# A change to a kernel

A Trainium2 kernel in Tile for eight cores. Each change is traced through the code before it is run; then its result is given, and at the end why.

## The inputs

From the reference program:

~~~python
D_MODEL = 1024
BATCH = 1
SEQ = 1024
DEPTH = 1
GRID_W = 64
N_HEADS_A = 8
HEAD_DIM = 64
W_ATTN = N_HEADS_A * HEAD_DIM
WIN_H = 8
WIN_W = 16
N_BLOCKS_B = 8
BLOCK_W = 64
W_LRU = N_BLOCKS_B * BLOCK_W
CONV_W = 4
C_LRU = 8.0
SPLITS = (W_ATTN, W_ATTN, W_ATTN, W_ATTN, W_LRU, W_LRU, D_MODEL, D_MODEL)
D_IN = sum(SPLITS)
ALPHA = (2 * DEPTH) ** 0.25
BETA = (8 * DEPTH) ** -0.25
LN_EPS = 1e-5
kernel_name = "hybrid_natten_rglru_deepnorm_encoder"
_drawn_inputs = setup_float32
def setup_float32(seed: int = 0) -> dict:
    key = jax.random.key(0)
    ks = jax.random.split(key, 16)
    f32 = jnp.float32
    D = D_MODEL
    x = jax.random.normal(ks[0], (BATCH, SEQ, D), f32)
    emb_ln_g = 1.0 + 0.01 * jax.random.normal(ks[1], (D,), f32)
    emb_ln_b = 0.01 * jax.random.normal(ks[2], (D,), f32)
    w_in = jax.random.normal(ks[3], (DEPTH, D, D_IN), f32) * D ** -0.5
    rpb = 0.1 * jax.random.normal(ks[4], (DEPTH, N_HEADS_A, 2 * WIN_H - 1, 2 * WIN_W - 1), f32)
    conv_w = jax.random.normal(ks[5], (DEPTH, CONV_W, W_LRU), f32) * CONV_W ** -0.5
    conv_b = 0.01 * jax.random.normal(ks[6], (DEPTH, W_LRU), f32)
    lru_gate_w = jax.random.normal(ks[7], (DEPTH, 2, 2, N_BLOCKS_B, BLOCK_W, BLOCK_W), f32) * BLOCK_W ** -0.5
    lru_gate_b = 0.01 * jax.random.normal(ks[8], (DEPTH, 2, 2, N_BLOCKS_B, BLOCK_W), f32)
    a_c = jax.random.uniform(ks[9], (DEPTH, 2, W_LRU), f32, 0.9, 0.999)
    a_base = a_c ** (1.0 / C_LRU)
    lru_lambda = jnp.log(a_base) - jnp.log1p(-a_base)
    w_branch_attn = jax.random.normal(ks[10], (DEPTH, W_ATTN, D), f32) * (W_ATTN ** -0.5) * BETA
    w_branch_lru = jax.random.normal(ks[11], (DEPTH, W_LRU, D), f32) * (W_LRU ** -0.5) * BETA
    b_merge = 0.01 * jax.random.normal(ks[12], (DEPTH, 2, D), f32)
    w_out = jax.random.normal(ks[13], (DEPTH, D, D), f32) * (D ** -0.5) * BETA
    ln_g = 1.0 + 0.01 * jax.random.normal(ks[14], (DEPTH, D), f32)
    ln_b = 0.01 * jax.random.normal(ks[15], (DEPTH, D), f32)
    return {"x": x, "emb_ln_g": emb_ln_g, "emb_ln_b": emb_ln_b, "w_in": w_in, "rpb": rpb,
            "conv_w": conv_w, "conv_b": conv_b, "lru_gate_w": lru_gate_w, "lru_gate_b": lru_gate_b,
            "lru_lambda": lru_lambda, "w_branch_attn": w_branch_attn, "w_branch_lru": w_branch_lru,
            "b_merge": b_merge, "w_out": w_out, "ln_g": ln_g, "ln_b": ln_b}
def setup_float32(seed=0):
    import zlib
    import numpy as np
    out = dict(_drawn_inputs(seed))
    spreads = {}
    factors = {'emb_ln_g': 5.257,
     'emb_ln_b': 4.091,
     'rpb': 8.0,
     'conv_b': 5.943,
     'lru_gate_b': 64.0,
     'w_branch_attn': 3.997,
     'b_merge': 35.963,
     'ln_g': 33.115,
     'ln_b': 32.956}
    for name, (base, spread) in spreads.items():
        noise = np.random.default_rng([zlib.crc32(name.encode()), seed]).standard_normal(out[name].shape)
        drawn = base * np.exp(spread * noise) if base else spread * noise
        out[name] = __import__('jax').numpy.asarray(drawn.astype(out[name].dtype))
    for name, factor in factors.items():
        out[name] = (out[name] * factor).astype(out[name].dtype)
    return out
def setup_inputs():
    return {k: jnp.asarray(v).astype(jnp.bfloat16) for k, v in setup_float32(0).items()}
~~~

## The kernel

This version passes the check below. Lines that stand in the diff are not repeated here, as marked.

~~~python
import contextlib
import math
import ml_dtypes
import numpy as np
import concourse.bass as bass
import concourse.tile as tile
from concourse import mybir
from concourse.replica_groups import get_cc_xor_peer_info
F32 = mybir.dt.float32
BF = mybir.dt.bfloat16
ACT = mybir.ActivationFunctionType
OP = mybir.AluOpType
# ... lines 13 to 19 stand in the diff
    return {
        "rpb": (None, S8, None, None),
        "conv_w": (None, None, S8),
        "conv_b": (None, S8),
        "lru_gate_w": (None, None, None, S8, None, None),
        "lru_gate_b": (None, None, None, S8, None),
        "lru_lambda": (None, None, S8),
    }
def _mask_tables():
    rows, cols = 16, 64
    rs = np.clip(np.arange(rows) - 4, 0, 8)
    cs = np.clip(np.arange(cols) - 8, 0, 48)
    q = np.zeros((64, rows, cols), np.float32)
    k = np.zeros((64, rows, cols), np.float32)
    for a in range(9):
        q[a] = (rs == a)[:, None]
        kr = np.arange(rows)
        k[a] = np.where((kr >= a) & (kr < a + 8), 0.0, BIG)[:, None]
    for a in range(49):
        q[9 + a] = (cs == a)[None, :]
        kc = np.arange(cols)
        k[9 + a] = np.where((kc >= a) & (kc < a + 16), 0.0, BIG)[None, :]
    q = q.reshape(64, 2, 8, 4, 16)[:, :, ::-1, :, ::-1].transpose(0, 1, 3, 2, 4)
    return np.ascontiguousarray(q.reshape(64, 1024)).astype(ml_dtypes.bfloat16), k.reshape(64, 1024).astype(ml_dtypes.bfloat16)
def _route(arm, r, xor):
    p = get_cc_xor_peer_info(arm.logical, xor)
    return r ^ xor, p.peer_pid, p.peer_routing_id, p.peer_dma_mask
def _split_masks(routes):
    far = [i for i, t in enumerate(routes) if t[3] != 0xFFFF]
    near = [i for i, t in enumerate(routes) if t[3] == 0xFFFF]
    used = 0
    masks = [0] * len(routes)
    for i in far + near:
        n = 0
        for e in range(16):
            if n < 2 and (routes[i][3] >> e) & 1 and not (used >> e) & 1:
                masks[i] |= 1 << e
                used |= 1 << e
                n += 1
        assert n == 2
    return masks
def _ap(t, offset, dims):
    return bass.AP(t, offset, dims)
def kernel(tc, ins, outs):
    nc = tc.nc
# ... lines 65 to 265 stand in the diff
        la = T("la", [128, 1024], F32)
        lq = T("lq", [128, 1024], F32)
# ... lines 268 to 292 stand in the diff
            nc.scalar.activation(lm[:, sl], lm[:, sl], ACT.Ln, bias=epsc[:, 2:3])
            nc.scalar.activation(lm[:, sl], lm[:, sl], ACT.Exp, scale=0.5, bias=epsc[:, 3:4])
            if c == 0:
                nc.vector.memset(lm[:, 0:1], 0.5)
            nc.vector.tensor_tensor(ti[:, sl], ti[:, sl], lm[:, sl], OP.mult)
            init = 0.0 if c == 0 else hl[:, 0:1]
            nc.vector.tensor_tensor_scan(hh[:, sl], la[:, sl], ti[:, sl], init, OP.mult, OP.add)
            if c == 0:
                nc.vector.tensor_copy(hl[:], hh[:, 511:512])
        yt = T("yt", [128, 1024])
        def lru_y(hf):
            sl = HS[hf]
            ps = pm.tile([64, 512], F32, name="mm")
# ... lines 306 to 373 stand in the diff
            sm = wk.tile([128, 1], F32, name="sm")
            nc.scalar.activation(p[:], ps[:], ACT.Exp, bias=mx[:], accum_out=sm[:])
# ... lines 376 to 386 stand in the diff
            for g in range(4):
# ... lines 388 to 417 stand in the diff
            for arm in tc.SwitchCoreId([mybir.EngineType.Pool], n=128):
                r = arm.logical % 8
                routes = [_route(arm, r, xr) for xr in range(8)]
                masks = _split_masks(routes)
                cc.remote_dma_fused([
                    bass.RemoteDMATransfer(dma_engine_mask=m, src=yt[:, dst * 128:(dst + 1) * 128],
                                           dst=bass.Dst(yr[:, r, :], rid=rid, pnc=pnc, write_sem=recv.sem))
                    for (dst, pnc, rid, _), m in zip(routes, masks)])
            cc.wait_inc(recv, 16, acquire=[yr[:]])
        mT = T("mT", [128, 8, 128])
        for hb2 in range(2):
            pa = pm.tile([128, 4, 128], F32, name="mm")
            pb = pm.tile([128, 4, 128], F32, name="mm")
            for m in range(4):
                mc = hb2 * 4 + m
                for r in range(8):
                    nc.tensor.matmul(pb[:, m, :], wab[0:64, r, mc * 128:(mc + 1) * 128], yr[0:64, r, :], start=(r == 0), stop=(r == 7))
                    nc.tensor.matmul(pa[:, m, :], wab[64:128, r, mc * 128:(mc + 1) * 128], yr[64:128, r, :], start=(r == 0), stop=(r == 7))
            t1 = wk.tile([128, 4, 128], F32, name="t1")
            t2 = wk.tile([128, 4, 128], F32, name="t2")
            nc.vector.tensor_tensor(t1[:], pa[:], sg[:, hb2 * 4:hb2 * 4 + 4, :], OP.mult)
            nc.vector.tensor_tensor(t2[:], pb[:], sg[:, 8 + hb2 * 4:12 + hb2 * 4, :], OP.mult)
            nc.vector.tensor_tensor(mT[:, hb2 * 4:hb2 * 4 + 4, :], t1[:], t2[:], OP.add)
        fin = T("fin", [128, 1024])
        pos = []
        st2 = T("st2", [128, 2, 6], F32)
        for n in range(2):
            ps = pm.tile([128, 512], F32, name="mm")
            for k in range(4):
                kc = n * 4 + k
                nc.tensor.matmul(ps[:, k * 128:(k + 1) * 128], ho[:, kc, :], ident[:], start=(k == 0), stop=False, skip_group_check=True)
            for k in range(8):
                nc.tensor.matmul(ps[:], mT[:, k, :], wo[:, k, n * 512:(n + 1) * 512], start=False, stop=(k == 7), skip_group_check=True)
            nc.vector.bn_stats(st2[:, n, :], ps[:])
            pos.append(ps)
        mv2 = T("mv2", [128, 2], F32)
        nc.vector.bn_aggr(mv2[:], st2[:].rearrange("p a b -> p (a b)"))
        rs2 = T("rs2", [128, 1], F32)
        nc.scalar.activation(rs2[:], mv2[:, 1:2], ACT.Ln, bias=epsc[:, 1:2])
        nc.scalar.activation(rs2[:], rs2[:], ACT.Exp, scale=-0.5)
        tn = T("tn", [128, 1024], F32)
        for n in range(2):
            nc.vector.scalar_tensor_tensor(tn[:, HS[n]], pos[n][:], mv2[:, 0:1], lngb[:, 0, HS[n]], OP.subtract, OP.mult)
        for n in range(2):
            nc.vector.scalar_tensor_tensor(fin[:, HS[n]], tn[:, HS[n]], rs2[:], lngb[:, 1, HS[n]], OP.mult, OP.add)
        ga = xall
        with tc.collective(replica_groups=GROUPS, shared_outs=[ga[:]], sems=4) as cc:
            for arm in tc.SwitchCoreId([mybir.EngineType.Pool], n=128):
                r = arm.logical % 8
                if r == 0:
                    cc.wait_entry_barrier(synchronizes=[ga[:]])
                    for n in range(2):
                        cc.wait_inc(cc.sems[2 * n], 3 * 16, acquire=[ga[:, 1:4, HS[n]]])
                        cc.wait_inc(cc.sems[2 * n + 1], 4 * 8, acquire=[ga[:, 4:8, HS[n]]])
                else:
                    _, pnc, rid, mask = _route(arm, r, r)
                    for n in range(2):
                        cc.remote_dma(ga[:, r, HS[n]], fin[:, HS[n]], remote_sem=cc.sems[2 * n + (r >= 4)], pid=pnc, routing_id=rid, dma_engine_mask=mask)
        o3 = out[0].rearrange("(r p) f -> p r f", p=128)
        for arm in tc.SwitchCoreId([mybir.EngineType.SP], n=128):
            if arm.logical % 8 == 0:
                nc.sync.dma_start(o3[:, 0, :], fin[:])
                for n in range(2):
                    nc.sync.dma_start(o3[:, 1:4, HS[n]], ga[:, 1:4, HS[n]])
                    nc.sync.dma_start(o3[:, 4:8, HS[n]], ga[:, 4:8, HS[n]])
~~~

## The check

Each version is built for the chip and then run in the instruction-level simulator with its race detector on. The run must end, and the outputs must be finite and agree with the reference within bounds. A version can fail by a data race, a semaphore race, a deadlock, NaN or inf, wrong values, a read of memory that it has not written, or a refusal by the build. The simulator fills memory that was never written with NaN and refuses most reads of bytes that still belong to an earlier tile. Tile gives a tile its slot at its first write; tiles of one tag take their slots in the order in which the code first writes them, while other ready work may be reordered; a deadlock over slots is found when the kernel is built.

## Change 1, to the kernel above

~~~diff
--- before.py
+++ after.py
@@ -13,7 +13,7 @@
 AX = mybir.AxisListType
 ALPHA = 2.0 ** 0.25
 EPS = 1e-5
-BIG = -32768.0
+BIG = -(2.0 ** 20)
 S8 = ("core_a", "core_b", "hbm")
 GROUPS = [list(range(8))]
 def input_shard_spec():
@@ -65,201 +65,210 @@
     out = outs[0]
     x = ins["x"]
     w_in = ins["w_in"]
+    ET = mybir.EngineType
     def hd(a):
         return a.tensor if isinstance(a, bass.AP) else a
     qm_np, km_np = _mask_tables()
-    ident_d = nc.inline_tensor(np.eye(128).astype(ml_dtypes.bfloat16), name="ident_c")
+    bf = ml_dtypes.bfloat16
+    ident_d = nc.inline_tensor(np.concatenate([np.eye(128), 8.0 * np.eye(128)], 1).astype(bf), name="ident_c")
     qm_d = nc.inline_tensor(qm_np, name="qmask_c")
     km_d = nc.inline_tensor(km_np, name="kmask_c")
+    sel = np.zeros((128, 3, 128), np.float32)
+    sel[4:6, 0] = 1.0
+    sel[0:2, 1] = 1.0
+    sel[:, 2, 0:3] = 1.0
+    sel_d = nc.inline_tensor(sel.reshape(128, 384).astype(bf), name="sel_c")
+    hl6 = np.zeros((6, 2), np.float32)
+    hl6[[0, 1], 0] = -1.0
+    hl6[3, 0] = 1.0
+    hl6[2, 1] = -1.0
+    hl6_d = nc.inline_tensor(hl6, name="hl_c")
     pid = nc.partition_id()
     with contextlib.ExitStack() as es:
         cp = es.enter_context(tc.sbuf_pool(name="const", bufs=1))
         wk = es.enter_context(tc.sbuf_pool(name="work", bufs=2))
-        pm = es.enter_context(tc.psum_pool(name="pmm", bufs=4))
+        pm = es.enter_context(tc.psum_pool(name="pmm", bufs=5))
         pt = es.enter_context(tc.psum_pool(name="ptr", bufs=2))
-        pv = es.enter_context(tc.psum_pool(name="ppv", bufs=2))
+        pv = es.enter_context(tc.psum_pool(name="ppv", bufs=1))
         dp = es.enter_context(tc.tile_pool(name="dram", bufs=1, space=bass.MemoryType.DRAM))
+        es.enter_context(tc.manual_schedule(engines={ET.PE, ET.Activation}))
         def T(name, shape, dt=BF):
             return cp.tile(shape, dt, name=name)
-        ident = T("ident", [128, 128])
-        nc.scalar.dma_start(ident[:], ident_d[:, :])
-        vecs = T("vecs", [32, 128])
-        nc.scalar.dma_start(vecs[0:8, :], ins["emb_ln_g"][:].rearrange("(k p) -> k p", p=128))
-        nc.scalar.dma_start(vecs[8:16, :], ins["emb_ln_b"][:].rearrange("(k p) -> k p", p=128))
-        nc.scalar.dma_start(vecs[16:32, :], ins["b_merge"][0].rearrange("t (k p) -> (t k) p", p=128))
         xall = T("xall", [128, 8, 1024])
         wr = T("wr", [128, 6, 8, 64])
         BASES = [2560, 2048, 512, 1024, 0, 1536]
+        ident2 = T("ident2", [128, 256])
+        ident = ident2[:, 0:128]
+        ident8 = ident2[:, 128:256]
+        vecs = T("vecs", [32, 128])
+        selt = T("selt", [128, 3, 128])
+        hlm = T("hlm", [6, 2], F32)
         def xload(t0, n):
             nc.sync.dma_start(xall[:, t0:t0 + n, :], x[0, t0 * 128:(t0 + n) * 128, :].rearrange("(i p) f -> p i f", p=128))
         def wslice(j):
             nc.sync.dma_start(wr[:, j, :, :], w_in[0].rearrange("(k p) c -> p k c", p=128)[:, :, bass.ds(pid * 64 + BASES[j], 64)])
+        nc.scalar.dma_start(ident2[:], ident_d[:, :])
         xload(0, 1)
         xload(1, 1)
+        nc.scalar.dma_start(vecs[0:8, :], ins["emb_ln_g"][:].rearrange("(k p) -> k p", p=128))
+        nc.scalar.dma_start(vecs[8:16, :], ins["emb_ln_b"][:].rearrange("(k p) -> k p", p=128))
+        nc.scalar.dma_start(vecs[16:32, :], ins["b_merge"][0].rearrange("t (k p) -> (t k) p", p=128))
         xload(2, 2)
+        nc.scalar.dma_start(selt[:], sel_d[:, :].rearrange("p (a b) -> p a b", a=3))
+        nc.scalar.dma_start(hlm[:], hl6_d[:, :])
         wslice(0)
         wslice(1)
         xload(4, 2)
         xload(6, 2)
         for j in range(2, 6):
             wslice(j)
+        nc.scalar.preload_act_table_set("natural_log_exp_and_others")
+        warm = T("warm", [128, 512])
+        nc.vector.memset(warm[:], 0.0)
         epsc = T("epsc", [128, 4], F32)
         for c, val in enumerate((EPS, EPS / (ALPHA * ALPHA), 1e-30, math.log(0.5))):
             nc.vector.memset(epsc[:, c:c + 1], val)
-        ones = T("ones", [1, 512])
-        nc.gpsimd.memset(ones[:], 1.0)
         u2 = T("u2", [128, 1027])
         nc.gpsimd.memset(u2[:, 0:2], 0.0)
         nc.gpsimd.memset(u2[:, 1024:1027], 0.0)
         gw = T("gw", [128, 2, 128])
         nc.gpsimd.memset(gw[:], 0.0)
-        lam = T("lam", [128, 1])
-        nc.gpsimd.dma_start(lam[:], ins["lru_lambda"][0].rearrange("a c -> (a c)").unsqueeze(1))
+        bz = T("bz", [128, 8, 6])
+        nc.gpsimd.memset(bz[:], 0.0)
         cw = T("cw", [128, 4])
         for d in range(2):
             nc.gpsimd.dma_start(cw[64 * d:64 * d + 64], _ap(hd(ins["conv_w"]), 0, [[1, 64], [64, 4]]), allow_slow_non_contiguous=True)
+        lam = T("lam", [128, 1])
+        nc.gpsimd.dma_start(lam[:], ins["lru_lambda"][0].rearrange("a c -> (a c)").unsqueeze(1))
         cb = T("cb", [128, 1])
         nc.gpsimd.dma_start(cb[:], _ap(hd(ins["conv_b"]), 0, [[0, 2], [1, 64], [1, 1]]), allow_slow_non_contiguous=True)
         gb = T("gb", [128, 2])
-        for d in range(2):
-            nc.gpsimd.dma_start(gb[64 * d:64 * d + 64], _ap(hd(ins["lru_gate_b"]), 128 * d, [[1, 64], [64, 2]]), allow_slow_non_contiguous=True)
-        for d in range(2):
-            nc.gpsimd.dma_start(gw[64 * d:64 * d + 64, :, 64 * d:64 * d + 64],
-                                ins["lru_gate_w"][0, d, :, 0].rearrange("g d e -> d g e"))
         qT = T("qT", [128, 1024])
         kT = T("kT", [128, 1024])
-        ql = T("ql", [128, 1024])
-        kl = T("kl", [128, 1024])
-        vps = pt.tile([128, 32], BF, name="tr")
-        nc.tensor.transpose(vps[:], vecs[:], ident[0:32, 0:32])
+        def warmup(n):
+            ps = pm.tile([128, 512], F32, name="mm")
+            for _ in range(n):
+                nc.tensor.matmul(ps[:], warm[:, 0:128], warm[:], start=True, stop=True)
+        warmup(6)
         vT = T("vT", [128, 32], F32)
-        nc.vector.tensor_copy(vT[:], vps[:])
-        vB = T("vB", [128, 24])
-        nc.vector.tensor_copy(vB[:, 0:16], vps[:, 0:16])
-        nc.vector.tensor_scalar(vB[:, 16:24], vps[:, 0:8], 0.125, None, OP.mult)
+        vB = T("vB", [128, 16])
         hb = T("hb", [128, 16], F32)
-        nc.vector.tensor_scalar(hb[:], vps[:, 16:32], 0.5, None, OP.mult)
+        def vec_prep():
+            vps = pt.tile([128, 32], BF, name="tr")
+            nc.tensor.transpose(vps[:], vecs[:], ident[0:32, 0:32])
+            nc.vector.tensor_copy(vB[:], vps[:, 0:16])
+            nc.vector.tensor_copy(bz[:, :, 3], vps[:, 8:16])
+            nc.vector.tensor_copy(vT[:], vps[:])
+            nc.vector.tensor_scalar(hb[:], vps[:, 16:32], 0.5, None, OP.mult)
         wf = T("wf", [128, 3, 8, 128])
-        wbr = T("wbr", [1, 3, 128])
+        wrow = T("wrow", [6, 3, 128])
+        shi = T("shi", [6, 3, 128])
+        slo = T("slo", [6, 128], F32)
         def fold_w(c):
             for h in range(2):
                 j = 2 * c + h
-                gcol = vB[:, 16:24] if j == 4 else vB[:, 0:8]
-                nc.gpsimd.tensor_tensor(wf[:, c, :, 64 * h:64 * h + 64], wr[:, j, :, :], gcol.unsqueeze(2).broadcast_to([128, 8, 64]), OP.mult)
-        def bias_row(c):
-            ps = pm.tile([1, 128], F32, name="mm")
+                nc.gpsimd.tensor_tensor(wf[:, c, :, 64 * h:64 * h + 64], wr[:, j, :, :], vB[:, 0:8].unsqueeze(2).broadcast_to([128, 8, 64]), OP.mult)
+        def sums(c):
+            ps = pm.tile([6, 128], F32, name="mm")
             for h in range(2):
                 for k in range(8):
-                    nc.tensor.matmul(ps[:, 64 * h:64 * h + 64], vB[:, 8 + k:9 + k], wr[:, 2 * c + h, k, :], start=(k == 0), stop=(k == 7))
-            if c == 2:
-                nc.vector.tensor_scalar(wbr[:, c, 0:64], ps[:, 0:64], 0.125, None, OP.mult)
-                nc.vector.tensor_copy(wbr[:, c, 64:128], ps[:, 64:128])
-            else:
-                nc.vector.tensor_copy(wbr[:, c, :], ps[:])
+                    nc.tensor.matmul(ps[:, 64 * h:64 * h + 64], bz[:, k, :], wr[:, 2 * c + h, k, :], start=(k == 0), stop=False)
+                for k in range(8):
+                    nc.tensor.matmul(ps[:, 64 * h:64 * h + 64], selt[:, 2, 0:6], wf[:, c, k, 64 * h:64 * h + 64], start=False, stop=(k == 7))
+            nc.vector.tensor_copy(shi[:, c, :], ps[:])
+            nc.vector.tensor_tensor(slo[:], ps[:], shi[:, c, :], OP.subtract)
+            nc.vector.tensor_scalar(slo[:], slo[:], hlm[:, 1:2], None, OP.mult)
+            nc.vector.scalar_tensor_tensor(wrow[:, c, :], shi[:, c, :], hlm[:, 0:1], slo[:], OP.mult, OP.add)
         xT = T("xT", [128, 8, 1024])
         mvs = T("mvs", [128, 8, 2], F32)
         rstd = T("rstd", [128, 8], F32)
+        cols = T("cols", [128, 8, 6])
+        rows6 = T("rows6", [6, 1024])
+        rsb = T("rsb", [128, 1024], F32)
         def stats(t):
             st = wk.tile([128, 2, 6], F32, name="st")
             for c in range(2):
                 nc.vector.bn_stats(st[:, c, :], xall[:, t, c * 512:(c + 1) * 512])
             nc.vector.bn_aggr(mvs[:, t, :], st[:].rearrange("p a b -> p (a b)"))
-        def rst(t0, n):
-            nc.scalar.activation(rstd[:, t0:t0 + n], mvs[:, t0:t0 + n, 1], ACT.Ln, bias=epsc[:, 0:1])
-            nc.scalar.activation(rstd[:, t0:t0 + n], rstd[:, t0:t0 + n], ACT.Exp, scale=-0.5)
-        def norm(t):
-            nc.vector.tensor_scalar(xall[:, t, :], xall[:, t, :], mvs[:, t, 0:1], rstd[:, t:t + 1], OP.subtract, OP.mult)
-        def trans(t):
+        def trans(t, eng):
             tr = pt.tile([128, 8, 128], BF, name="tr")
             for k in range(8):
-                nc.tensor.transpose(tr[:, k, :], xall[:, t, k * 128:(k + 1) * 128], ident[:])
-            nc.scalar.activation(xT[:, :, t * 128:(t + 1) * 128], tr[:], ACT.Copy)
+                nc.tensor.transpose(tr[:, k, :], xall[:, t, k * 128:(k + 1) * 128], ident)
+            dst = xT[:, :, t * 128:(t + 1) * 128]
+            if eng == "act":
+                nc.scalar.activation(dst, tr[:], ACT.Copy)
+            else:
+                nc.vector.tensor_copy(dst, tr[:])
+        HS = [slice(0, 512), slice(512, 1024)]
+        def row_vecs(hf):
+            ts = slice(4 * hf, 4 * hf + 4)
+            lv = wk.tile([128, 4], F32, name="lv")
+            nc.scalar.activation(lv[:], mvs[:, ts, 1], ACT.Ln, bias=epsc[:, 0:1])
+            nc.scalar.activation(rstd[:, ts], lv[:], ACT.Exp, scale=-0.5)
+            nc.scalar.activation(cols[:, ts, 3], lv[:], ACT.Exp, scale=0.5)
+            nc.vector.tensor_copy(cols[:, ts, 0:3:2], mvs[:, ts, 0:1].broadcast_to([128, 4, 2]))
+            nc.vector.tensor_tensor(cols[:, ts, 1], mvs[:, ts, 0], cols[:, ts, 0], OP.subtract)
+            nc.vector.tensor_copy(cols[:, ts, 4], rstd[:, ts])
+            nc.vector.tensor_tensor(cols[:, ts, 5], rstd[:, ts], cols[:, ts, 4], OP.subtract)
+            ps = pt.tile([6, 4, 128], BF, name="tr")
+            for i in range(4):
+                nc.tensor.transpose(ps[:, i, :], cols[:, 4 * hf + i, :], ident)
+            nc.vector.tensor_copy(rows6[:, HS[hf]], ps[:].rearrange("p a b -> p (a b)"))
+            pb = pm.tile([128, 512], F32, name="mm")
+            nc.tensor.matmul(pb[:], selt[0:6, 0, :], rows6[:, HS[hf]], start=True, stop=True)
+            nc.scalar.activation(rsb[:, HS[hf]], pb[:], ACT.Copy)
         def proj(hf, c):
             ps = pm.tile([128, 512], F32, name="mm")
             for k in range(8):
-                nc.tensor.matmul(ps[:], wf[:, c, k, :], xT[:, k, hf * 512:(hf + 1) * 512], start=(k == 0), stop=False)
-            nc.tensor.matmul(ps[:], wbr[:, c, :], ones[:], start=False, stop=True)
+                nc.tensor.matmul(ps[:], wf[:, c, k, :], xT[:, k, HS[hf]], start=(k == 0), stop=False)
             return ps
+        def proj_end(ps, hf, c):
+            nc.tensor.matmul(ps[:], wrow[:, c, :], rows6[:, HS[hf]], start=False, stop=True)
         zb = T("zb", [64, 1024])
         szb = T("szb", [64, 1024])
         za = T("za", [128, 1024])
         sza = T("sza", [128, 1024])
         vTt = T("vTt", [128, 4, 16, 32])
-        def ev_u(hf):
-            sl = slice(hf * 512, (hf + 1) * 512)
-            ps = proj(hf, 0)
-            nc.scalar.activation(u2[0:64, 2 + hf * 512:2 + hf * 512 + 512], ps[64:128, :], ACT.Copy)
-            nc.vector.tensor_copy(u2[64:128, 1 + 512 * (1 - hf):1 + 512 * (1 - hf) + 512], ps[64:128, ::-1])
-            nc.scalar.activation(zb[:, sl], ps[0:64, :], ACT.Copy)
-        def ev_kv(hf):
-            sl = slice(hf * 512, (hf + 1) * 512)
-            ps = proj(hf, 1)
-            nc.scalar.activation(kT[0:64, sl], ps[0:64, :], ACT.Copy)
-            nc.vector.tensor_tensor(kl[0:64, sl], ps[0:64, :], kT[0:64, sl], OP.subtract)
-            for i, (g0, gs, c0, cstep) in enumerate(((0, 3, 0, 32), (1, 1, 8, 16))):
-                src = _ap(ps.tensor, ps[64:128, c0:c0 + 1].offset, [list(ps[64:128, 0:1].ap[0]), [cstep, 2], [64, 8], [1, 32]])
+        def ev_u(ps, hf):
+            sl = HS[hf]
+            nc.vector.tensor_tensor(u2[0:64, 2 + hf * 512:2 + hf * 512 + 512], ps[64:128, :], rsb[64:128, sl], OP.mult)
+            nc.scalar.activation(u2[64:128, 1 + 512 * (1 - hf):1 + 512 * (1 - hf) + 512], u2[0:64, 2 + hf * 512:2 + hf * 512 + 512][:, ::-1], ACT.Copy)
+            nc.vector.tensor_tensor(zb[:, sl], ps[0:64, :], rsb[0:64, sl], OP.mult)
+        def ev_kv(ps, hf):
+            sl = HS[hf]
+            nc.vector.scalar_tensor_tensor(kT[0:64, sl], ps[0:64, :], 0.125, rsb[0:64, sl], OP.mult, OP.mult)
+            pp = list(ps[64:128, 0:1].ap[0])
+            rp = list(rsb[64:128, 0:1].ap[0])
+            for g0, gs, c0, cstep in ((0, 3, 0, 32), (1, 1, 8, 16)):
+                src = _ap(ps.tensor, ps[64:128, c0:c0 + 1].offset, [pp, [cstep, 2], [64, 8], [1, 32]])
+                rsv = _ap(rsb.tensor, rsb[64:128, hf * 512 + c0:hf * 512 + c0 + 1].offset, [rp, [cstep, 2], [64, 8], [1, 32]])
                 dst = (vTt[64:128, 0:4:3, :, :] if gs == 3 else vTt[64:128, 1:3, :, :])[:, :, 8 * hf:8 * hf + 8, :]
-                if i == 0:
-                    nc.scalar.activation(dst, src, ACT.Copy)
-                else:
-                    nc.vector.tensor_copy(dst, src)
-        def ev_qz(hf):
-            sl = slice(hf * 512, (hf + 1) * 512)
-            ps = proj(hf, 2)
+                nc.vector.tensor_tensor(dst, src, rsv, OP.mult)
+        def ev_qz(ps, hf):
+            sl = HS[hf]
             src = ps[0:64, :].rearrange("p (r g c) -> p r g c", g=4, c=16)[:, ::-1, :, ::-1]
+            rsv = rsb[0:64, sl].rearrange("p (r g c) -> p r g c", g=4, c=16)[:, ::-1, :, ::-1]
             dst = qT[0:64, sl].rearrange("p (g r c) -> p r g c", g=4, c=16)
-            nc.scalar.activation(dst, src, ACT.Copy)
-            nc.vector.tensor_tensor(ql[0:64, sl].rearrange("p (g r c) -> p r g c", g=4, c=16), src, dst, OP.subtract)
-            nc.scalar.activation(za[64:128, sl], ps[64:128, :], ACT.Tanh, scale=0.5)
-            nc.vector.scalar_tensor_tensor(sza[64:128, sl], za[64:128, sl], 1.0, ps[64:128, :], OP.add, OP.mult)
-        stats(0)
-        stats(1)
-        rst(0, 2)
-        fold_w(0)
-        bias_row(0)
-        stats(2)
-        stats(3)
-        for t in (0, 1):
-            norm(t)
-            trans(t)
-        rst(2, 2)
-        stats(4)
-        stats(5)
-        for t in (2, 3):
-            norm(t)
-            trans(t)
-        rst(4, 2)
-        ev_u(0)
-        fold_w(1)
-        bias_row(1)
-        fold_w(2)
-        bias_row(2)
-        stats(6)
-        stats(7)
-        for t in (4, 5):
-            norm(t)
-            trans(t)
-        rst(6, 2)
-        for t in (6, 7):
-            norm(t)
-            trans(t)
-        ev_u(1)
+            nc.vector.tensor_tensor(dst, src, rsv, OP.mult)
+            nc.vector.tensor_tensor(za[64:128, sl], ps[64:128, :], rsb[64:128, sl], OP.mult)
         lsm = T("lsm", [128, 6], F32)
-        nc.scalar.activation(lsm[:, 0:1], lam[:], ACT.Abs)
-        nc.scalar.activation(lsm[:, 1:2], lsm[:, 0:1], ACT.Exp, scale=-1.0)
-        nc.scalar.activation(lsm[:, 2:3], lsm[:, 1:2], ACT.Ln, bias=1.0)
-        nc.vector.tensor_scalar(lsm[:, 3:4], lam[:], -1.0, 0.0, OP.mult, OP.max)
-        nc.vector.tensor_tensor(lsm[:, 3:4], lsm[:, 3:4], lsm[:, 2:3], OP.add)
-        nc.vector.tensor_scalar(lsm[:, 4:5], lsm[:, 3:4], -4.0, None, OP.mult)
-        nc.vector.tensor_scalar(lsm[:, 5:6], lsm[:, 3:4], 4.0, None, OP.mult)
         gbh = T("gbh", [128, 2], F32)
-        nc.vector.tensor_scalar(gbh[:], gb[:], 0.5, None, OP.mult)
         cbf = T("cbf", [128, 1], F32)
-        nc.vector.tensor_copy(cbf[:], cb[:])
         dg = T("dg", [128, 4, 128])
-        idb = ident[:].unsqueeze(1).broadcast_to([128, 4, 128])
-        nc.vector.tensor_tensor(dg[0:64], idb[0:64], cw[0:64, :].unsqueeze(2).broadcast_to([64, 4, 128]), OP.mult)
-        nc.vector.tensor_tensor(dg[64:128], idb[64:128], cw[64:128, ::-1].unsqueeze(2).broadcast_to([64, 4, 128]), OP.mult)
+        def lru_consts_act():
+            nc.scalar.activation(lsm[:, 0:1], lam[:], ACT.Abs)
+            nc.scalar.activation(lsm[:, 1:2], lsm[:, 0:1], ACT.Exp, scale=-1.0)
+            nc.scalar.activation(lsm[:, 2:3], lsm[:, 1:2], ACT.Ln, bias=1.0)
+        def lru_consts():
+            nc.vector.tensor_scalar(lsm[:, 3:4], lam[:], -1.0, 0.0, OP.mult, OP.max)
+            nc.vector.tensor_tensor(lsm[:, 3:4], lsm[:, 3:4], lsm[:, 2:3], OP.add)
+            nc.vector.tensor_scalar(lsm[:, 4:5], lsm[:, 3:4], -4.0, None, OP.mult)
+            nc.vector.tensor_scalar(lsm[:, 5:6], lsm[:, 3:4], 4.0, None, OP.mult)
+            nc.vector.tensor_scalar(gbh[:], gb[:], 0.5, None, OP.mult)
+            nc.vector.tensor_copy(cbf[:], cb[:])
+            idb = ident.unsqueeze(1).broadcast_to([128, 4, 128])
+            nc.gpsimd.tensor_tensor(dg[0:64], idb[0:64], cw[0:64, :].unsqueeze(2).broadcast_to([64, 4, 128]), OP.mult)
+            nc.gpsimd.tensor_tensor(dg[64:128], idb[64:128], cw[64:128, ::-1].unsqueeze(2).broadcast_to([64, 4, 128]), OP.mult)
         uc = T("uc", [128, 1024])
         tr_ = T("th_r", [128, 1024], F32)
         ti = T("th_i", [128, 1024], F32)
@@ -268,25 +277,21 @@
         lm = T("lm", [128, 1024], F32)
         hh = T("hh", [128, 1024])
         hl = T("hl", [128, 1], F32)
-        HS = [slice(0, 512), slice(512, 1024)]
-        def lru_a(c):
-            sl = HS[c]
+        def lru_conv(c):
             ps = pm.tile([128, 512], F32, name="mm")
             for j in range(4):
                 nc.tensor.matmul(ps[:], dg[:, j, :], u2[:, c * 512 + j:c * 512 + j + 512], start=(j == 0), stop=(j == 3))
-            nc.vector.tensor_scalar(uc[:, sl], ps[:], cbf[:], None, OP.add)
-            psr = pm.tile([128, 512], F32, name="mm")
-            nc.tensor.matmul(psr[:], gw[:, 0, :], uc[:, sl], start=True, stop=True)
-            nc.scalar.activation(tr_[:, sl], psr[:], ACT.Tanh, scale=0.5, bias=gbh[:, 0:1])
-            psi = pm.tile([128, 512], F32, name="mm")
-            nc.tensor.matmul(psi[:], gw[:, 1, :], uc[:, sl], start=True, stop=True)
-            nc.scalar.activation(ti[:, sl], psi[:], ACT.Tanh, scale=0.5, bias=gbh[:, 1:2])
+            nc.vector.tensor_scalar(uc[:, HS[c]], ps[:], cbf[:], None, OP.add)
+        def lru_gate(c, g, dst):
+            ps = pm.tile([128, 512], F32, name="mm")
+            nc.tensor.matmul(ps[:], gw[:, g, :], uc[:, HS[c]], start=True, stop=True)
+            nc.scalar.activation(dst[:, HS[c]], ps[:], ACT.Tanh, scale=0.5, bias=gbh[:, g:g + 1])
         def lru_b(c):
             sl = HS[c]
             nc.scalar.activation(la[:, sl], tr_[:, sl], ACT.Exp, scale=lsm[:, 4:5], bias=lsm[:, 4:5])
             nc.scalar.activation(lq[:, sl], tr_[:, sl], ACT.Tanh, scale=lsm[:, 5:6], bias=lsm[:, 5:6])
+            nc.scalar.activation(lm[:, sl], la[:, sl], ACT.Square)
             nc.vector.scalar_tensor_tensor(ti[:, sl], ti[:, sl], 1.0, uc[:, sl], OP.add, OP.mult)
-            nc.scalar.activation(lm[:, sl], la[:, sl], ACT.Square)
             nc.vector.scalar_tensor_tensor(lm[:, sl], lm[:, sl], 1.0, lq[:, sl], OP.add, OP.mult)
         def lru_c(c):
             sl = HS[c]
@@ -306,68 +311,64 @@
             nc.tensor.matmul(ps[:], ident[:, 0:64], hh[:, sl], start=True, stop=False)
             nc.tensor.matmul(ps[:], ident[:, 64:128], hh[:, HS[1 - hf]][:, ::-1], start=False, stop=True)
             nc.vector.scalar_tensor_tensor(yt[0:64, sl], ps[:], 0.5, szb[:, sl], OP.mult, OP.mult)
-        lru_a(0)
-        ev_kv(0)
-        lru_a(1)
-        ev_kv(1)
-        lru_b(0)
-        lru_b(1)
-        nc.scalar.activation(szb[:], zb[:], ACT.Tanh, scale=0.5)
-        ev_qz(0)
-        ev_qz(1)
-        nc.vector.scalar_tensor_tensor(szb[:], szb[:], 1.0, zb[:], OP.add, OP.mult)
-        nc.gpsimd.dma_start(qT[64:128, :], qm_d[:, :])
-        nc.gpsimd.dma_start(kT[64:128, :], km_d[:, :])
-        nc.gpsimd.memset(ql[64:128, :], 0.0)
-        nc.gpsimd.memset(kl[64:128, :], 0.0)
+        K0 = [0, 8, 24, 32]
+        KIND = [0, 1, 1, 2]
         PAD = 160
         rpad = dp.tile([1, PAD * 2 + 465], BF, name="rpad")
-        rph = ins["rpb"][0, 0].rearrange("a b -> (a b)").unsqueeze(0)
-        rt = rpad[:, :]
-        nc.sync.dma_start(rpad[:, PAD:PAD + 465], rph)
-        nc.sync.dma_start(_ap(rt.tensor, rt.offset, [[PAD + 465, 2], [1, PAD]]), _ap(rph.tensor, rph.offset, [[0, 2], [1, PAD]]))
         bias = T("bias", [128, 6, 384])
         ub = dp.tile([3, 16, 23 * 32], BF, name="ub")
-        ut = ub[:, :, :]
-        for s in range(3):
-            nc.sync.dma_start(ub[s].rearrange("p (r j) -> p r j", j=32),
-                              _ap(rt.tensor, rt.offset + PAD - 4 * 31 - 8 * s, [[1, 16], [31, 23], [1, 32]]))
-        for R in range(2):
+        def late_small_loads():
+            q = nc.gpsimd
+            for d in range(2):
+                q.dma_start(gb[64 * d:64 * d + 64], _ap(hd(ins["lru_gate_b"]), 128 * d, [[1, 64], [64, 2]]), allow_slow_non_contiguous=True)
+            for d in range(2):
+                q.dma_start(gw[64 * d:64 * d + 64, :, 64 * d:64 * d + 64],
+                            ins["lru_gate_w"][0, d, :, 0].rearrange("g d e -> d g e"))
+        def bias_loads():
+            q = nc.gpsimd
+            q.dma_start(qT[64:128, :], qm_d[:, :])
+            q.dma_start(kT[64:128, :], km_d[:, :])
+            rph = ins["rpb"][0, 0].rearrange("a b -> (a b)").unsqueeze(0)
+            rt = rpad[:, :]
+            ut = ub[:, :, :]
+            q.dma_start(rpad[:, PAD:PAD + 465], rph)
+            q.dma_start(_ap(rt.tensor, rt.offset, [[PAD + 465, 2], [1, PAD]]), _ap(rph.tensor, rph.offset, [[0, 2], [1, PAD]]))
             for s in range(3):
-                nc.sync.dma_start(bias[:, R * 3 + s, :],
-                                  _ap(ut.tensor, ut.offset + s * 16 * 736 + (4 - 4 * R) * 32, [[32, 8], [736, 16], [1, 384]]))
+                q.dma_start(ub[s].rearrange("p (r j) -> p r j", j=32),
+                            _ap(rt.tensor, rt.offset + PAD - 4 * 31 - 8 * s, [[1, 16], [31, 23], [1, 32]]))
+            for R in range(2):
+                for s in range(3):
+                    q.dma_start(bias[:, R * 3 + s, :],
+                                _ap(ut.tensor, ut.offset + s * 16 * 736 + (4 - 4 * R) * 32, [[32, 8], [736, 16], [1, 384]]))
         wg = T("wg", [128, 8, 2048])
-        for c in range(4):
-            nc.sync.dma_start(wg[:, :, c * 512:(c + 1) * 512],
-                              w_in[0].rearrange("(k p) c -> p k c", p=128)[:, :, 3072 + c * 512:3072 + (c + 1) * 512])
         wab = T("wab", [128, 8, 1024])
-        nc.sync.dma_start(wab[0:64, :, :], ins["w_branch_lru"][0].rearrange("(r p) n -> p r n", p=64))
-        nc.sync.dma_start(wab[64:128, :, :], ins["w_branch_attn"][0].rearrange("(r p) n -> p r n", p=64))
         wo = T("wo", [128, 8, 1024])
-        nc.sync.dma_start(wo[:], ins["w_out"][0].rearrange("(k p) n -> p k n", p=128))
         lngb = T("lngb", [128, 2, 1024])
-        nc.sync.dma_start(lngb[:, 0, :], ins["ln_g"][0:1, :].partition_broadcast(128) if hasattr(ins["ln_g"][0:1, :], "partition_broadcast") else _ap(hd(ins["ln_g"]), 0, [[0, 128], [1, 1024]]))
-        nc.sync.dma_start(lngb[:, 1, :], ins["ln_b"][0:1, :].partition_broadcast(128) if hasattr(ins["ln_b"][0:1, :], "partition_broadcast") else _ap(hd(ins["ln_b"]), 0, [[0, 128], [1, 1024]]))
-        K0 = [0, 8, 24, 32]
-        KIND = [0, 1, 1, 2]
+        def bulk_loads():
+            q = nc.sync
+            for c in range(4):
+                q.dma_start(wg[:, :, c * 512:(c + 1) * 512],
+                            w_in[0].rearrange("(k p) c -> p k c", p=128)[:, :, 3072 + c * 512:3072 + (c + 1) * 512])
+            q.dma_start(wab[0:64, :, :], ins["w_branch_lru"][0].rearrange("(r p) n -> p r n", p=64))
+            q.dma_start(wab[64:128, :, :], ins["w_branch_attn"][0].rearrange("(r p) n -> p r n", p=64))
+            q.dma_start(wo[:], ins["w_out"][0].rearrange("(k p) n -> p k n", p=128))
+            q.dma_start(lngb[:, 0, :], _ap(hd(ins["ln_g"]), 0, [[0, 128], [1, 1024]]))
+            q.dma_start(lngb[:, 1, :], _ap(hd(ins["ln_b"]), 0, [[0, 128], [1, 1024]]))
         va = T("va", [128, 4, 4, 64])
-        vps2 = pt.tile([128, 4, 4, 64], BF, name="tr")
-        for rc in range(4):
-            for g in range(4):
-                nc.tensor.transpose(vps2[:, rc, g, :], vTt[64:128, g, 4 * rc:4 * rc + 4, :].rearrange("p r c -> p (r c)"), ident[64:128, 64:128])
-        nc.vector.tensor_copy(va[:], vps2[:])
         k3 = kT[:, :].rearrange("p (r c) -> p r c", c=64)
-        kl3 = kl[:, :].rearrange("p (r c) -> p r c", c=64)
         z3 = sza[:, :].rearrange("p (r c) -> p r c", c=64)
         y3 = yt[:, :].rearrange("p (r c) -> p r c", c=64)
-        def att(R, g, po):
+        def v_tr():
+            vps2 = pt.tile([128, 4, 4, 64], BF, name="tr")
+            for rc in range(4):
+                for g in range(4):
+                    nc.tensor.transpose(vps2[:, rc, g, :], vTt[64:128, g, 4 * rc:4 * rc + 4, :].rearrange("p r c -> p (r c)"), ident[64:128, 64:128])
+            nc.vector.tensor_copy(va[:], vps2[:])
+        def att_s(R, g):
             ps = pm.tile([128, 384], F32, name="mm")
             qs = slice(R * 512 + g * 128, R * 512 + g * 128 + 128)
-            rw = (slice(4 * R, 4 * R + 12), slice(K0[g], K0[g] + 32))
-            nc.tensor.matmul(ps[:], qT[:, qs], k3[:, rw[0], rw[1]], start=True, stop=False)
-            nc.tensor.matmul(ps[:], qT[:, qs], kl3[:, rw[0], rw[1]], start=False, stop=False)
-            nc.tensor.matmul(ps[:], ql[:, qs], k3[:, rw[0], rw[1]], start=False, stop=False)
-            nc.tensor.matmul(ps[:], ident[:], bias[:, R * 3 + KIND[g], :], start=False, stop=True)
+            nc.tensor.matmul(ps[:], qT[:, qs], k3[:, 4 * R:4 * R + 12, K0[g]:K0[g] + 32], start=True, stop=False)
+            nc.tensor.matmul(ps[:], ident, bias[:, R * 3 + KIND[g], :], start=False, stop=True)
             mx = wk.tile([128, 1], F32, name="mx")
             nc.vector.tensor_reduce(mx[:], ps[:], AX.X, OP.max, negate=True)
             p = wk.tile([128, 384], BF, name="p")
@@ -376,11 +377,15 @@
             rv = wk.tile([128, 1], F32, name="rv")
             nc.vector.reciprocal(rv[:], sm[:])
             nc.vector.tensor_scalar(p[:], p[:], rv[:], None, OP.mult)
+            return p
+        def att_t(R, g, p):
             tp = pt.tile([128, 3, 128], BF, name="tr")
             for c in range(3):
-                nc.tensor.transpose(tp[:, c, :], p[:, c * 128:(c + 1) * 128], ident[:])
+                nc.tensor.transpose(tp[:, c, :], p[:, c * 128:(c + 1) * 128], ident)
             pT = wk.tile([128, 3, 128], BF, name="pT")
-            nc.any.tensor_copy(pT[:], tp[:])
+            nc.vector.tensor_copy(pT[:], tp[:])
+            return pT
+        def att_v(R, g, pT, po):
             for c in range(3):
                 nc.tensor.matmul(po[64:128, g, :], va[:, R + c, g, :], pT[:, c, :], start=(c == 0), stop=(c == 2), tile_position=(0, 64))
         def att_out(R, po):
@@ -388,30 +393,124 @@
                 nc.vector.scalar_tensor_tensor(y3[64:128, 8 * R:8 * R + 8, 16 * g:16 * g + 16],
                                                po[64:128, g, ::-1].rearrange("p (r c) -> p r c", c=16), 0.5,
                                                z3[64:128, 8 * R:8 * R + 8, 16 * g:16 * g + 16], OP.mult, OP.mult)
+        ho = T("ho", [128, 8, 128])
+        hof = T("hof", [128, 8, 128], F32)
+        mub = T("mub", [128, 128], F32)
+        rso = T("rso", [128, 128], F32)
+        sg = T("sg", [128, 16, 128])
+        def own_rows():
+            po_ = pm.tile([128, 2, 128], F32, name="mm")
+            own = rows6[:, bass.ds(pid * 128, 128)]
+            nc.tensor.matmul(po_[:, 0, :], selt[0:6, 1, :], own, start=True, stop=True)
+            nc.tensor.matmul(po_[:, 1, :], selt[0:6, 0, :], own, start=True, stop=True)
+            nc.scalar.activation(mub[:], po_[:, 0, :], ACT.Copy)
+            nc.scalar.activation(rso[:], po_[:, 1, :], ACT.Copy)
+            bc = [128, 8, 128]
+            nc.gpsimd.tensor_tensor(hof[:], xT[:, :, bass.ds(pid * 128, 128)], mub[:].unsqueeze(1).broadcast_to(bc), OP.subtract)
+            nc.gpsimd.tensor_tensor(hof[:], hof[:], rso[:].unsqueeze(1).broadcast_to(bc), OP.mult)
+            for k in range(8):
+                nc.vector.tensor_scalar(ho[:, k, :], hof[:, k, :], vT[:, k:k + 1], vT[:, 8 + k:9 + k], OP.mult, OP.add)
+        gps = {}
+        def gate_mm(mc):
+            if mc % 4 == 0:
+                gps[mc // 4] = pm.tile([128, 4, 128], F32, name="mm")
+            ps = gps[mc // 4]
+            for k in range(8):
+                nc.tensor.matmul(ps[:, mc % 4, :], wg[:, k, mc * 128:(mc + 1) * 128], ho[:, k, :], start=(k == 0), stop=(k == 7))
+        def gate_act(b4):
+            for m in range(4):
+                mc = b4 * 4 + m
+                nc.scalar.activation(sg[:, mc, :], gps[b4][:, m, :], ACT.Tanh, scale=0.5, bias=hb[:, mc:mc + 1])
+            hs = 0.5 / ALPHA
+            nc.vector.tensor_scalar(sg[:, b4 * 4:b4 * 4 + 4, :], sg[:, b4 * 4:b4 * 4 + 4, :], hs, hs, OP.mult, OP.add)
+        trans(0, "act")
+        vec_prep()
+        stats(0)
+        fold_w(0)
+        trans(1, "act")
+        stats(1)
+        trans(2, "act")
+        stats(2)
+        lru_consts_act()
+        trans(3, "act")
+        stats(3)
+        sums(0)
+        row_vecs(0)
+        pz0 = proj(0, 0)
+        proj_end(pz0, 0, 0)
+        trans(4, "act")
+        stats(4)
+        ev_u(pz0, 0)
+        lru_consts()
+        late_small_loads()
+        trans(5, "act")
+        stats(5)
+        fold_w(1)
+        trans(6, "act")
+        stats(6)
+        trans(7, "act")
+        stats(7)
+        pz1 = proj(1, 0)
+        sums(1)
+        row_vecs(1)
+        proj_end(pz1, 1, 0)
+        ev_u(pz1, 1)
+        fold_w(2)
+        bulk_loads()
+        bias_loads()
+        pk0 = proj(0, 1)
+        proj_end(pk0, 0, 1)
+        lru_conv(0)
+        lru_conv(1)
+        ev_kv(pk0, 0)
+        lru_gate(0, 0, tr_)
+        lru_gate(0, 1, ti)
+        lru_gate(1, 0, tr_)
+        lru_gate(1, 1, ti)
+        lru_b(0)
+        pk1 = proj(1, 1)
+        proj_end(pk1, 1, 1)
+        ev_kv(pk1, 1)
+        lru_b(1)
+        sums(2)
+        nc.scalar.activation(szb[:], zb[:], ACT.Tanh, scale=0.5)
+        pq0 = proj(0, 2)
+        proj_end(pq0, 0, 2)
+        ev_qz(pq0, 0)
+        pq1 = proj(1, 2)
+        proj_end(pq1, 1, 2)
+        ev_qz(pq1, 1)
+        v_tr()
+        nc.scalar.activation(sza[64:128, :], za[64:128, :], ACT.Tanh, scale=0.5)
+        own_rows()
+        nc.scalar.preload_act_table_set("natural_log_exp_and_others")
         lru_c(0)
         lru_c(1)
-        lru_y(0)
-        lru_y(1)
-        for R in range(2):
-            po = pv.tile([128, 4, 128], F32, name="pv")
-            for g in range(4):
-                att(R, g, po)
-            att_out(R, po)
-        ho = T("ho", [128, 8, 128])
-        for k in range(8):
-            nc.vector.tensor_scalar(ho[:, k, :], xT[:, k, bass.ds(pid * 128, 128)], vT[:, k:k + 1], vT[:, 8 + k:9 + k], OP.mult, OP.add)
-        sg = T("sg", [128, 16, 128])
-        for b4 in range(4):
-            ps = pm.tile([128, 4, 128], F32, name="mm")
-            for m in range(4):
-                mc = b4 * 4 + m
-                for k in range(8):
-                    nc.tensor.matmul(ps[:, m, :], wg[:, k, mc * 128:(mc + 1) * 128], ho[:, k, :], start=(k == 0), stop=(k == 7))
-            for m in range(4):
-                mc = b4 * 4 + m
-                nc.scalar.activation(sg[:, mc, :], ps[:, m, :], ACT.Tanh, scale=0.5, bias=hb[:, mc:mc + 1])
-            hs = 0.5 / ALPHA
-            nc.vector.tensor_scalar(sg[:, b4 * 4:b4 * 4 + 4, :], sg[:, b4 * 4:b4 * 4 + 4, :], hs, hs, OP.mult, OP.add)
+        nc.vector.scalar_tensor_tensor(szb[:], szb[:], 1.0, zb[:], OP.add, OP.mult)
+        nc.vector.scalar_tensor_tensor(sza[64:128, :], sza[64:128, :], 1.0, za[64:128, :], OP.add, OP.mult)
+        tiles = [(R, g) for R in range(2) for g in range(4)]
+        ps_, pts = {}, {}
+        ps_[0] = att_s(*tiles[0])
+        ps_[1] = att_s(*tiles[1])
+        nc.scalar.preload_act_table_set("exp_and_others")
+        pos_ = [pv.tile([128, 4, 128], F32, name="pv"), None]
+        for i in range(8):
+            gate_mm(2 * i)
+            pts[i] = att_t(*tiles[i], ps_[i])
+            if i == 0:
+                lru_y(0)
+                lru_y(1)
+            gate_mm(2 * i + 1)
+            if i + 2 < 8:
+                ps_[i + 2] = att_s(*tiles[i + 2])
+            att_v(*tiles[i], pts[i], pos_[tiles[i][0]])
+            if i % 2 == 1:
+                gate_act(i // 2)
+            if i == 3:
+                att_out(0, pos_[0])
+                pos_[1] = pv.tile([128, 4, 128], F32, name="pv")
+        att_out(1, pos_[1])
+        nc.scalar.preload_act_table_set("natural_log_exp_and_others")
         yr = T("yr", [128, 8, 128])
         with tc.collective(replica_groups=GROUPS, shared_outs=[yr[:]], sems=1) as cc:
             (recv,) = cc.sems
~~~

### Trace

1. Hunks in the diff's order.
 - BIG becomes -2^20, which feeds the table `k`.
 - Constants: `ident2`, `selt` and `hlm` are added. PSUM pools become mm 5, tr 2, pv 1. PE and Activation go under `manual_schedule`.
 - Loads are reordered. `ones`, `ql`, `kl` and `wbr` go; `warm` and `bz` come. The `gb` and `gw` DMAs leave the top.
 - The LayerNorm is folded into the projection: `sums`, `row_vecs`, `cols`, `rows6`, `rsb`, `wrow`.
 - The evictions multiply by `rsb`; 0.125 moves to `kT`.
 - `lru_consts`, `late_small_loads`, `bias_loads` and `bulk_loads` become functions.
 - Attention is split into `att_s`, `att_t`, `att_v`; `own_rows`, `gate_mm` and `gate_act` are added; a new driver sequence calls everything.

2. Mask. With `kT[64:128]` holding 0 or -2^20 and `qT[64:128]` holding 0 or 1, allowed keys add exactly 0, and forbidden keys add -2^20 or -2^21, which Exp turns into 0. Both values are exact in bf16. The 0.125 touches only `kT[0:64]`, so the mask rows keep their size.

3. PSUM. 5 + 2 + 1 slots of one bank make 8 banks, the whole of PSUM. The widest tr tile is `[128, 8, 128]` bf16, 2048 bytes; mm and pv tiles reach 512 fp32, 2048 bytes. Each fits one bank.

4. Is the folded algebra right? `sums` gives rows 0 to 2 the column sums S of `wf` (`sel[:, 2, 0:3] = 1.0`), and row 3 the product with emb_ln_b (`bz[:, :, 3]`). With `hl6`, `wrow` is -S_hi, -S_hi, -S_lo, b, 0, 0. `cols` is mean_hi, mean_lo, mean_hi, std, rstd_hi, rstd_lo. `proj_end` therefore adds -mean·S + std·b, and multiplying by rstd leaves the normalised projection plus b. `sel[4:6, 0]` selects both rstd parts for `rsb`; `sel[0:2, 1]` selects the mean for `mub`. The algebra closes.

5. Accumulation flags in `sums`: h=0 runs 16 matmuls, start at the first and stop at the last; h=1 then starts in the same bank. That start clears written-bits but not data, as the Trainium skill's PSUM page says, and h=0 is already finished. `pz1` stays open across `sums(1)` and `row_vecs(1)`, whose tiles are live in other slots: three mm tiles of five.

6. Slots in the attention loop, with PE and ACT in written order. Before i=0: ps_[0], ps_[1]. Trip i=0 adds gps[0] and two lru_y tiles, five in all, then `att_s` of tile 2. Its slot comes from ps_[0], whose last reader is the Exp written earlier on ACT. `p` has two slots: tile 2 needs `att_t(0)` done, and that is written earlier. A middle trip, i=4, first writes pos_[1], whose single pv slot waits on `att_out(0)`, written at i=3. At i=7 no further `att_s` comes. No cycle appears.

7. Halo of `u2`. `ev_u` hf=0 writes 2:514 below and 513:1025 above; hf=1 writes 514:1026 below and 1:513 above. Columns 0 and 1026 keep the memset zeros, as does 1 below and 1025 above. The reversed ACT copy reads `u2[0:64]` after the vector write of it. `lru_conv(0)` follows both calls.

8. SBUF space, 32-byte padded bytes per partition. Through `hlm`: 24096. With warm, epsc, u2, gw, bz and four small vectors: 27968. qT, kT, vT, vB, hb: 32288. wf, wrow, shi, slo: 40480. xT, mvs, rstd, cols, rows6, rsb: 63200. zb, szb, za, sza, vTt, lsm, gbh, cbf, dg: 76608. uc, the five fp32 LRU buffers, hh, hl, yt: 103264. bias, wg, wab, wo, lngb: 177504. va, ho, hof, mub, rso, sg: 190816. yr, mT, fin, st2, mv2, rs2, tn: 201184. The work pool is 2 × 5824 = 11648, total 212832. Against about 208 KiB it just fits.

9. Who writes each moved operand before its first read? Take `lru_consts()`: it reads `lam`, `lsm`, `gb`, `cb`, `cw`, `ident`. `lam`, `cw` and `cb` have their `nc.gpsimd.dma_start` lines at the top. `lsm[:, 2:3]` comes from `lru_consts_act()`, called after `stats(2)`.

10. `gb` is different. At the top only `gb = T("gb", [128, 2])` remains; its two DMAs are deleted there. The only writer is `q.dma_start(gb[64 * d:64 * d + 64], ...)` inside `late_small_loads()`. The driver reads `ev_u(pz0, 0)`, `lru_consts()`, `late_small_loads()`. So `nc.vector.tensor_scalar(gbh[:], gb[:], 0.5, None, OP.mult)` is traced before either DMA into `gb`.

11. Could something still order the load first? Dependencies are tracked in traced order, so the read finds no earlier writer, and the later DMAs become write-after-read against it. VectorE is outside `manual_schedule`, but reordering other ready work does not reverse that edge. `gb` is a bufs=1 const tile with no other write, no memset. The read meets memory with no first write, or NaN that would go through `gbh` as the bias of `lru_gate` into every LRU value.

12. `gw`, the other part of `late_small_loads()`: memset at the top, DMAs before `lru_gate(0, 0, tr_)`. This one closes. `bias`, `qT[64:128]` and `kT[64:128]` are filled by `bias_loads()` before `att_s`. `wg`, `wab`, `wo`, `lngb` are filled by `bulk_loads()` before `gate_mm`. `cols` has all six columns written before the transposes; `rows6` has both halves before `own_rows()`.

13. Operand legality of the new ops: `hof` and `dg` run on GpSimd with SBUF operands only; vector evictions have one PSUM input each; `ps[:, i, :]` transposes keep bf16. Nothing here fails.

14. Weighing: the only fault found is the read of `gb` ahead of its first write, present on every schedule and met well before any output could show NaN. Expected: the check stops on a read of unwritten memory, either when the tile without a first write is met or when the simulator runs that vector instruction.

Verdict before the run: it reads memory that it has not written, or goes out of bounds (chance of passing: 4 in 100).

### Result

The version read memory that it had not written, or went out of bounds.

~~~text
concourse.bass_interp.WorkerFailure: Worker process crashed during simulation: 1 (exit code 1), 2 (exit code 1), 3 (exit code 1), 4 (exit code 1), 5 (exit code 1), 6 (exit code 1), 7 (exit code 1), 8 (exit code 1)
Worker 1 raised RuntimeError: Attempt to read data for sbuf tensor gb_165 (id: 20) accessed memory that's uninitialized
(The other workers' errors are in this exception's `raised`, and on stderr.)
~~~

## Trying a fix

Steps 10 and 11 found this fault: worker 1's message names sbuf tensor `gb_165`, the tile `gb` that `lru_consts()` reads into `gbh`. The repair traces `late_small_loads()`, its only writer, before that call.

~~~diff
--- before.py
+++ after.py
@@ -442,6 +442,6 @@
         stats(4)
         ev_u(pz0, 0)
+        late_small_loads()
         lru_consts()
-        late_small_loads()
         trans(5, "act")
         stats(5)
~~~

With the two calls swapped, both `gb` DMAs precede the `gbh` read in traced order, so the read waits for both halves; the `gw` DMAs still follow its memset. No tile, slot or byte is added. The remaining risk lies behind the old stop: the folded LayerNorm, and q and k without their low parts, whose rounding enters large attention logits and could exceed the bounds. A pass remains more likely. Chance of passing: 77 in 100.

The patched version passed the check.

The pass confirms that the swap cures the fault in the simulator: `gb` has both writers traced before its read. It also clears the forecast's doubt about rounding for these inputs; the patched version was not run on a chip. Of the lines in `lru_consts()`, only the `gbh` line reads `gb`, so only that line takes a dependency on the `gb` loads. Putting only the `gbh` line after `late_small_loads()` is another place, untested.

## Why change 1 failed

Tile takes its dependencies from the accesses in traced order, and that rule decides the case: a load traced after a read is ordered behind it, so no schedule lets the data arrive first. In the original kernel the `gb` DMAs stood far above the `gbh` line.

A chip would be harmed too: `gbh` would be half of whatever bytes lay there, and `lru_gate` uses it as the Tanh bias for every gate value (not run).

The trace in hindsight. The forecast was right. Step 10 decided it, and step 11 closed the escape through reordering; both hold. The recount of step 8 gives 201184 + 11648 = 212832 bytes, which just fits in about 208 KiB. The result settles the doubt left in steps 11 and 14 about where the check stops: the program was built, and the simulator refused the read. The patched version keeps the mask, the folded normalisation, the PSUM split and the loop order of steps 2 to 7 unchanged, so its pass supports those closures in the simulator. Step 6 leans on Tile's slot order and no printed line contradicts it.

To carry over. When a change moves loads into helper functions called later from a driver sequence, list for each moved tile its first read in call order and confirm that every write whose data that read needs is traced before it; an earlier memset, as `gw` has, would hide a late load from the check for unwritten memory but would not supply its data.
